# A change to a kernel

A Trainium2 kernel in raw Bass. Each change is traced through the code before it is run; then its result is given, and at the end why.

## The inputs

From the reference program:

~~~python
D_MODEL = 1024
BATCH = 1
SEQ = 512
DEPTH = 2
GRID_W = 64
CTX_LEN = 256
N_MIXERS = 2
D_FF = 4 * D_MODEL
N_MOD = 6
NORM_EPS = 1e-6
MLA_HEADS = 8
MLA_NOPE = 128
MLA_ROPE = 64
MLA_V = 128
MLA_Q_RANK = 384
MLA_KV_RANK = 256
ROPE_BASE = 10000.0
Q_BLOCK = 128
GLA_HEADS = 4
GLA_DK = D_MODEL // 2 // GLA_HEADS
GLA_DV = D_MODEL // GLA_HEADS
GLA_GATE_RANK = 16
GLA_TAU = 16.0
GLA_CHUNK = 64
N_MIXERS_2 = 4
DN_ALPHA = (2.0 * DEPTH) ** 0.25
DN_BETA = (8.0 * DEPTH) ** -0.25
LN_EPS = 1e-5
GDN_HEADS = 8
GDN_DK = D_MODEL // GDN_HEADS
GDN_DV = D_MODEL // GDN_HEADS
GDN_CONV = 4
GDN_CHUNK = 64
RET_HEADS = 4
RET_DK = D_MODEL // RET_HEADS
RET_DV = 2 * D_MODEL // RET_HEADS
RET_CHUNK = 128
RET_ROPE_BASE = 10000.0
GMLP_CHUNK = 128
GMLP_WIDTH = 2 * D_MODEL
GMLP_GROUPS = 8
SB_HEADS = 16
SB_DH = D_MODEL // SB_HEADS
SB_BLOCK = 128
FFN_HIDDEN = ((8 * D_MODEL // 3 + 255) // 256) * 256
FFN_CONV = 3
F32 = jnp.float32
_drawn_inputs = setup_inputs
def setup_inputs(seed=0):
    out = dict(first_inputs(seed))
    for name, value in second_inputs(seed + 1).items():
        if name != "x":
            out[name + "_2"] = value
    return out
def setup_inputs(seed=0):
    import zlib
    import numpy as np
    out = dict(_drawn_inputs(seed))
    spreads = {}
    factors = {'mla_g_q': 8.0,
     'mla_g_kv': 5.35,
     'gla_b_gate': 3.069,
     'gla_g_o': 51.139,
     'cond_b_2': 34.928,
     'ada_b_2': 4.539,
     'ffn_conv_b_2': 8.0,
     'gdn_norm_w_2': 21.352}
    for name, (base, spread) in spreads.items():
        noise = np.random.default_rng([zlib.crc32(name.encode()), seed]).standard_normal(out[name].shape)
        drawn = base * np.exp(spread * noise) if base else spread * noise
        out[name] = jnp.asarray(drawn.astype(out[name].dtype))
    for name, factor in factors.items():
        out[name] = (out[name] * factor).astype(out[name].dtype)
    return out
~~~

## The kernel

This version passes the check below. Parts that the changes do not touch are left out, as marked.

~~~python
import numpy as np
import concourse.bass as bass
from concourse import mybir
from contextlib import ExitStack
ACT = mybir.ActivationFunctionType
ALU = mybir.AluOpType
F32 = mybir.dt.float32
F32R = mybir.dt.float32r
U32 = mybir.dt.uint32
XY = mybir.AxisListType.XY
P = 128
D = 1024
DB = D // P
CTX, SEQ = 256, 512
T = CTX + SEQ
# ... lines 16 to 18 left out
HID = 2816
HIDB = HID // P
MLA_H, NOPE, ROPE, Q_RANK, KV_RANK = 8, 128, 64, 384, 256
# ... lines 22 to 25 left out
QT, KT = T // P, T // P
LT = SEQ // P
LEVELS = [1, 2, 4, 8, 16, 32, 64]
VEC = {}
# ... lines 30 to 61 left out
GROUP0, UNIT0, GROUPS, UNITS, SPLIT0 = {}, {}, {}, {}, {}
# ... lines 63 to 76 left out
MOD_N = 512
MOD_CHUNKS = 6 * D // MOD_N
# ... lines 79 to 89 left out
NORMS = {}
# ... lines 91 to 96 left out
    NORMS[_s] = (_k, _b, _n)
    _b += _n
ADDED = ("y0", "y1", "y0m", "y1m")
class Steps:
    def __init__(self, eng, sem):
        self.eng, self.sem, self.n, self.it, self.per, self.local = eng, sem, 0, None, 0, 0
    def did(self, ins):
        ins.then_inc(self.sem, 1)
        if self.it is None:
            self.n += 1
        else:
            self.local += 1
    def settle(self, but=0):
        v = self.n - but if self.it is None else self.it * self.per + (self.n + self.local - but)
        self.eng.wait_ge(self.sem, v)
    def enter(self, it, per):
        self.it, self.per, self.local = it, per, 0
    def leave(self, iterations):
        assert self.local == self.per, (self.local, self.per)
        self.n, self.it = self.n + iterations * self.per, None
def first_and_second_block(nc, A, out):
    ctx = ExitStack()
    with ctx:
        def sb(name, shape, dt=F32):
            return ctx.enter_context(nc.sbuf_tensor(name, shape, dt))
        def sem(name):
            return ctx.enter_context(nc.semaphore(name))
# ... lines 124 to 129 left out
        xT = sb("xT", [P, DB, T])
        base_tab = sb("base_tab", [P, 2 * P])
        ident, ones = base_tab[:, 0:P], base_tab[:, P:2 * P]
# ... lines 133 to 136 left out
        dcol = sb("dcol", [P, 4, 4, DB, 2])
        ln_col = sb("ln_col", [P, 3, 2, DB])
        eps = sb("eps", [P, 2])
        sq = sb("sq", [P, 2, T])
        rstd = sb("rstd", [P, T])
# ... lines 142 to 172 left out
        sc = ctx.enter_context(nc.psum_tensor("sc", [P, 2, 2, 512], F32))
        at = [0]
# ... lines 175 to 186 left out
        at[0] = 0
        o_tok = carve(LT, D)
        at[0] = 0
        split_parts = carve(3, DB, T)
        y_mlp = carve(DB, T)
        relu = sq
        at[0] = 0
        y_mla = carve(DB, T)
        at[0] = 0
        y_gla = carve(DB, SEQ)
        at[0] = 0
        hid2 = carve(HIDB, SEQ)
        at[0] = 2 * HIDB * SEQ
# ... lines 200 to 202 left out
        at[0] = 0
# ... lines 204 to 220 left out
        at[0] = 0
# ... lines 222 to 231 left out
        at[0] = at_q
        g_kEt = carve(2, 5 * P)
        at[0] = at_S
# ... lines 235 to 240 left out
        at[0] = 3 * DB * T
# ... lines 242 to 249 left out
        at[0] = G_OUT_AT
        g_out = carve(DB, SEQ)
        at[0] = 0
# ... lines 253 to 273 left out
        at[0] = D_OUT_AT
        d_out = carve(GDN_H, SEQ)
        at[0] = 0
# ... lines 277 to 314 left out
        acc_ready = sem("acc_ready")
# ... lines 316 to 321 left out
        ada_done, mod_ready = sem("ada_done"), sem("mod_ready")
        mod_loaded = [sem(f"mod_loaded{s}") for s in range(max(MOD_SLOTS))]
        mod_used = [sem(f"mod_used{s}") for s in range(max(MOD_SLOTS))]
        mod_summed = sem("mod_summed")
# ... lines 326 to 328 left out
        n_sq, n_used = sem("n_sq"), sem("n_used")
        n_std = sem("n_std")
# ... lines 331 to 336 stand in the diff
        p_inv = sem("p_inv")
        relu_free = sem("relu_free")
# ... lines 339 to 357 left out
        def unit(stage, j):
            return acc[:, (UNIT0[stage] + j) % 2]
# ... lines 360 to 373 left out
        def parts(s, k, n):
# ... lines 375 to 394 left out
        def finished(eng, stage, it, j):
            eng.wait_ge(acc_ready, UNIT0[stage] + j + 1 + it * UNITS[stage])
        def emptied(eng, stage, it, j):
            u = UNIT0[stage] + j
            eng.wait_ge(acc_free[u % 2], u // 2 + 1 + it * (UNITS[stage] // 2))
        def claim(eng, stage, it, j):
            u = UNIT0[stage] + j
            if u >= 2:
# ... lines 403 to 408 stand in the diff
            t, r, _ = VEC[name]
            return cols[:, t, r + i:r + i + 1]
        def vec(name, i, n):
            t, r, _ = VEC[name]
            return cols[:, t, r + i:r + i + n]
        def dyncol(name, i):
            t, r, _ = VEC[name]
# ... lines 416 to 418 left out
        def level(l, e, it, heads=12):
# ... lines 420 to 422 left out
        def piece(phase, it, p, by=1):
# ... lines 424 to 428 left out
        def loop_piece(it, p, by=1):
# ... lines 430 to 447 left out
        def _(sp):
# ... lines 449 to 457 left out
            def blocks(w):
# ... lines 459 to 523 left out
            def ffn(i):
# ... lines 525 to 528 left out
                wv, nk = blocks(A["ffn_down_2"][i]), HIDB // 2
# ... lines 530 to 548 left out
        def _(pool):
# ... lines 550 to 552 left out
            for p in range(FIRST_PIECES):
                i, k = divmod(p, DB)
                pool.wait_ge(mod_used[p % FIRST_SLOTS], first_piece(p))
                pool.dma_start(first_w[p % FIRST_SLOTS],
                               w[:, k, 2 * D + i * MOD_N:2 * D + (i + 1) * MOD_N]).then_inc(mod_loaded[p % FIRST_SLOTS], 16)
            with pool.Fori(0, MLA_H // 2) as it:
                for p in range(FIRST_LOOP):
                    s = p % FIRST_SLOTS
                    pool.wait_ge(mod_used[s], loop_piece(it, p))
                    if p < DB:
                        pool.dma_start(first_w[s], w[:, p, bass.ds(it * MOD_N + (2 * D + FIRST_CHUNKS * MOD_N), MOD_N)]).then_inc(mod_loaded[s], 16)
                    else:
                        k = 2 * (p - DB)
# ... lines 566 to 571 stand in the diff
                with pool.Fori(0, MOD_CHUNKS // per) as it:
                    for p in range(MOD_PIECES[phase]):
                        i, k = divmod(p, DB)
                        s = p % MOD_SLOTS[phase]
                        pool.wait_ge(mod_used[s], piece(phase, it, p))
                        pool.dma_start(mod_w[s], w[:, k, bass.ds(it * (per * MOD_N) + i * MOD_N, MOD_N)]).then_inc(mod_loaded[s], 16)
        @block.tensor
        def _(pe):
            def group(stage, it, j, k, n):
# ... lines 581 to 590 left out
            def block_ready(k, after):
                if after is not None:
                    pe.wait_ge(h_ready, after + k + 1)
# ... lines 594 to 603 left out
            def square_sum(name, n, blocks=None):
                _, b0, nb = NORMS[name]
                for b in blocks or range(nb):
                    pe.wait_ge(n_sq, b0 + b + 1)
                    s = sq[:, (b0 + b) % 2]
                    if n == T:
                        for h in range(2):
                            last = pe.matmul(sc[:, 0, h, 0:HALF], ones, s[:, h * HALF:(h + 1) * HALF],
                                             start=b == 0, stop=b == nb - 1)
                    else:
                        last = pe.matmul(sc[:, 0, 0, 0:n], ones, s[:, 0:n], start=b == 0, stop=b == nb - 1)
                    last.then_inc(n_used, 1)
            def added_sum(name, n, begins=False):
                _, b0, nb = NORMS[name]
                for i, (done, count) in enumerate(((n_used, b0 + nb - 1), (n_sq, b0 + nb))):
                    pe.wait_ge(done, count)
                    if n == T:
                        for h in range(2):
                            begun[0], begins = begins, False
                            last = mm(sc[:, 0, h, 0:HALF], ones, sq[:, i, h * HALF:(h + 1) * HALF], i == 0, i == 1)
# ... lines 624 to 634 stand in the diff
            n = vec_rows[0]
            pe.transpose(acc[:, 1, 1, 0:n], vrow[0:n, 0, :], ident[0:n, 0:n]).then_inc(first_turned, 1)
# ... lines 637 to 682 left out
            def mod_sum(phase, it, i, nv):
                p, per = i * DB + DB - 1, MOD_N // P
                pe.wait_ge(mod_used[p % MOD_SLOTS[phase]], piece(phase, it, p) + 1)
                for m in range(per):
                    for v in range(nv):
                        c = MOD_AT + (i * per + m) * nv + v
                        last = pe.matmul(mod_psum[:, bass.ds(it * (MOD_PIECES[phase] // DB * per * nv) + c, 1)],
                                         mod_acc[:, i % 2, v, m * P:(m + 1) * P], ones[:, 0:1], start=True, stop=True)
                last.then_inc(mod_summed, 1)
# ... lines 692 to 716 left out
            with pe.Fori(0, MLA_H // 2) as it:
# ... lines 718 to 752 left out
                def turn(n):
                    nk = 2 if n % QT < 2 else KT
# ... lines 755 to 760 left out
                def weigh(n):
                    e, nk = n // QT, 2 if n % QT < 2 else KT
# ... lines 763 to 793 left out
                        last = mm(o, w[a][:, k, m:m + rows], b, start and i == 0, stop and i == 2)
                return last
# ... lines 796 to 803 stand in the diff
                        for v in range(2):
                            claim(pe, stage, 0, v)
                        for v, k in turns(nk):
# ... lines 807 to 815 left out
                    if j % per == 0:
                        w = split_group(stage, 0, j // per, nk, per * P)
                    claim(pe, stage, 0, j)
                    for k in range(nk):
                        if j == 0:
# ... lines 821 to 828 stand in the diff
            def input_split(k, before):
                pe.wait_ge(x_split, before + k + 1)
# ... lines 831 to 991 left out
            for j in range(2):
                claim(pe, "gdn_gate", 0, j)
                linear(unit("gdn_gate", j), w_ab, 8 * j, seq_h, SEQ, DB, rows=GDN_H,
                       after=32 if j == 0 else None).then_inc(acc_ready, 1)
# ... lines 996 to 1019 left out
            def gdn_pair(it, final):
# ... lines 1021 to 1133 left out
                for e in range(2):
                    last = pe.matmul(unit(S, 27)[:, e, :], ones, sq[:, e, 0:SEQ], start=True, stop=True)
                last.then_inc(acc_ready, 1)
# ... lines 1137 to 1143 stand in the diff
                    for j in range(2):
                        w = split_group(up, it, j, DB, 256)
# ... lines 1146 to 1155 left out
                        for b in range(2):
                            if i == 0 and b == 1:
                                mod_sum(2, it, 0, 1)
                            for k in range(DB):
                                if b == 0 and k == DB // 2:
                                    second_half(up, it, j)
# ... lines 1162 to 1171 stand in the diff
                            if k % nk == nk // 2:
                                second_half(S, it, g)
                            if j == 0 and k % 2 == 0:
                                pe.wait_ge(h2_split, HIDB // 2 * i + k // 2 + 1)
# ... lines 1176 to 1188 stand in the diff
                    w = split_group(S, it, j, DB, 256)
                    claim(pe, S, it, u)
# ... lines 1191 to 1240 left out
                for b in range(4):
                    last = pe.matmul(unit(S, 10)[:, 0, :], ones, r_o[:, b, :], start=b == 0, stop=b == 3)
                last.then_inc(acc_ready, 1)
                claim(pe, S, it, 11)
                for b in range(4):
# ... lines 1246 to 1257 stand in the diff
                    pe.wait_ge(o_moved, t - 1)
                for b in range(DB):
                    last = pe.transpose(flat(sc[:, t % 2])[:, b * P:(b + 1) * P],
                                        xT[:, b, CTX + t * P:CTX + (t + 1) * P], ident)
                last.then_inc(o_turned, 1)
        @block.scalar
        def _(act):
# ... lines 1265 to 1269 left out
            def squares(name, src, n, ready=None):
                _, b0, nb = NORMS[name]
                for b in range(nb):
                    if ready is not None:
                        ready(b)
                    if name in ADDED:
                        act.wait_ge(n_used, b0 + (b if b != 1 else 0))
                    elif b0 + b >= 2:
                        act.wait_ge(n_used, b0 + b - 1)
                    f(squared(name, b)[:, 0:n], src(b), ACT.Square).then_inc(n_sq, 1)
            def deviation(name, n, width, e=0):
                k, b0, nb = NORMS[name]
                act.wait_ge(n_used, b0 + nb)
                i, o = (sc[:, 0, :, 0:HALF], halves(rstd)) if n == T else (sc[:, 0, 0, 0:n], rstd[:, 0:n])
                st.did(f(o, i, ACT.Ln, scale=1.0 / width, bias=eps[:, e:e + 1]))
                st.settle()
                f(o, o, ACT.Exp, scale=-0.5).then_inc(n_std, 1)
# ... lines 1287 to 1292 left out
            def affine(l, q, n, mul0, split=False):
                for b in range(DB):
                    act.wait_ge(n_mul, mul0 + b + 1)
                    if n == T:
                        f(hT[:, b, 0:CTX], hT[:, b, 0:CTX], ACT.Identity, scale=dcol[:, l, q, b, 1:2],
                          bias=mod[:, l, 24 * (q // 2) + b, 1:2])
                    f(hT[:, b, CTX:T], hT[:, b, CTX:T], ACT.Identity, scale=dcol[:, l, q, b, 0:1],
                      bias=mod[:, l, 24 * (q // 2) + b, 0:1]).then_inc(h_ready, 1)
                    if split:
                        high_input(n, b, mul0)
            def modulate(l, q, x0):
                for b in range(DB):
                    act.wait_ge(x_ready, x0 + b + 1)
                    f(hT[:, b, CTX:T], xT[:, b, CTX:T], ACT.Identity, scale=dcol[:, l, q, b, 0:1],
                      bias=mod[:, l, 24 * (q // 2) + b, 0:1]).then_inc(h_ready, 1)
            def modulate_normed(i, mul0, h0, holes):
                for b in range(DB):
                    act.wait_ge(n_mul, mul0 + b + 1)
                    f(hT[:, b, CTX:T], xT[:, b, CTX:T], ACT.Identity, scale=ln_col[:, i, 0, b:b + 1],
                      bias=ln_col[:, i, 1, b:b + 1]).then_inc(h_ready, 1)
                    high_input(SEQ, b, h0, holes)
            def layer_norm_out(l, i, mul0):
                for b in range(DB):
                    act.wait_ge(n_mul, mul0 + b + 1)
                    f(xT[:, b, CTX:T], xT[:, b, CTX:T], ACT.Identity, scale=col("ln_g_2", (2 * l + i) * DB + b),
                      bias=col("ln_b_2", (2 * l + i) * DB + b)).then_inc(x_ready, 1)
            def x_at(b0, seq=False):
                return lambda b: act.wait_ge(x_ready, b0 + b + 1)
            def y_at(stage):
                def at(b):
# ... lines 1323 to 1353 left out
            scale = (NOPE + ROPE) ** -0.5
            S = "mla_pair"
            with act.Fori(0, MLA_H // 2) as it:
                def turned(n):
                    nk = 2 if n % QT < 2 else KT
# ... lines 1359 to 1365 left out
                for n in range(2 * QT):
# ... lines 1367 to 1371 left out
                    f(o, i, ACT.Exp, bias=small[:, n % 2, 1:2], scale=scale,
                      accum_out=small[:, n % 2, 2:3]).then_inc(p_exp, 1)
                    if n:
                        turned(n - 1)
# ... lines 1376 to 1393 stand in the diff
                    hi = x_lo[:, b, :] if stage == "mla_out" else x[0][2]
                    f(hi, src[b], ACT.Copy).then_inc(o_high, 1)
            def mlp(i, n):
                S = f"mlp{i}"
                def quarter(it, final):
                    for u in range(16):
                        if u % 2 == 0 and u < 14:
                            high_weights(S, it, u // 2 + 1)
                        elif u == 14 and not final:
                            high_weights(S, it + 1, 0)
                        if u < 8:
                            finished(act, S, it, u)
                            act.wait_ge(relu_free, it * 8 + (32 * i + u + 1))
                            r = relu[:, u % 2, 0:n]
                            if n == T:
                                free(f(halves(r), unit(S, u)[:, :, 0:HALF], ACT.Relu), S, u)
                            else:
                                free(f(r, unit(S, u)[:, 0, 0:n], ACT.Relu), S, u)
                            emptied(act, S, it, u)
                            f(r, r, ACT.Square).then_inc(hid_square, 1)
                            act.wait_ge(hid_square, it * 8 + (32 * i + u + 1))
                            f(hid_hi[:, u, 0:n], r, ACT.Copy).then_inc(hid_high, 1)
# ... lines 1416 to 1429 left out
            x_seq = lambda b: xT[:, b, CTX:T]
# ... lines 1431 to 1512 left out
            per = 5
# ... lines 1514 to 1555 left out
            with act.Fori(0, GDN_H // 2) as it:
# ... lines 1557 to 1578 left out
                for j, y in ((1, d_U), (2, d_Y)):
                    emptied(act, S, it, j)
                    f(y, y, ACT.Exp, scale=-0.5).then_inc(d_len, 1)
# ... lines 1582 to 1584 left out
                f(d_ET, d_ET, ACT.Exp).then_inc(d_exp, 1)
# ... lines 1586 to 1591 left out
                for l in range(1, 7):
# ... lines 1593 to 1595 left out
                    if l == 2:
                        finished(act, S, it, 9)
                        f(d_v, d_gcR, ACT.Exp).then_inc(d_exp, 1)
# ... lines 1599 to 1605 left out
                f(sq[:, :, 0:SEQ], d_o, ACT.Square).then_inc(d_sq, 1)
                finished(act, S, it, 27)
# ... lines 1608 to 1616 stand in the diff
                    high_weights(up, it, 1)
                    finished(act, up, it, 0)
                    act.wait_ge(f_conv, it * 1 + (HIDB // 2 * i + i + 1))
                    free(f(gpad[:, :, 2:SEQ + 2], unit(up, 0), ACT.Copy), up, 0)
                    act.wait_ge(f_conv, it * 1 + (HIDB // 2 * i + i + 2))
# ... lines 1622 to 1627 left out
                    f(hid2_hi[:, bass.ds(it * 2, 2), :], hid2[:, bass.ds(it * 2, 2), :], ACT.Copy).then_inc(h2_high, 1)
# ... lines 1629 to 1631 left out
                pair(HIDB // 2 - 1, True)
                functions(LN_EXP)
            act.wait_ge(d_done, GDN_H // 2 + 1)
# ... lines 1635 to 1650 stand in the diff
            S = "ret_head"
            def ret_head(it, final):
                for i in range(2):
                    high_weights(S, it, 1 + i)
# ... lines 1655 to 1670 left out
                for b in range(4):
# ... lines 1672 to 1675 left out
                    f(r_sqr[:, b, :], r_o[:, b, :], ACT.Square).then_inc(r_sq, 1)
# ... lines 1677 to 1679 left out
                f(rstd[:, 0:SEQ], rstd[:, 0:SEQ], ACT.Exp, scale=-0.5).then_inc(r_dev, 1)
            with act.Fori(0, RET_H - 1) as it:
                ret_head(it, False)
            ret_head(RET_H - 1, True)
            act.wait_ge(r_done, RET_H + 1)
            out_highs("ret_out", [r_out[:, b, :] for b in range(2 * DB)])
# ... lines 1686 to 1699 stand in the diff
            st = Steps(dve, dve_step)
            tt, ts, stt, cp = dve.tensor_tensor, dve.tensor_scalar, dve.scalar_tensor_tensor, dve.tensor_copy
            MUL, ADD, SUB, MIN, MAX = ALU.mult, ALU.add, ALU.subtract, ALU.min, ALU.max
            def deviation_of(name):
                k, _, _ = NORMS[name]
                dve.wait_ge(n_std, k + 1)
            def add_square(name, b, n):
                _, b0, _ = NORMS[name]
                dve.wait_ge(n_sq, b0 + b + 1)
                if b > 1:
                    dve.wait_ge(n_used, b0 + b)
                tt(sq[:, 0, 0:n], sq[:, 0, 0:n], sq[:, 1, 0:n], ADD).then_inc(n_used, 1 if b > 1 else 2)
            def over_deviation(out, n, x0=None, holes=False):
                for b in range(DB):
                    tt(out[:, b, T - n:T], xT[:, b, T - n:T], rstd[:, 0:n], MUL).then_inc(n_mul, 1)
                    if x0 is not None and b >= 2:
                        low_input(n, b - 2, x0, holes)
                if x0 is not None:
                    low_input(n, DB - 2, x0, holes)
                    low_input(n, DB - 1, x0, holes)
# ... lines 1720 to 1753 left out
            def modulation(l, i0, i1, nv, src=None):
# ... lines 1755 to 1779 left out
            def mod_piece(phase, it, p, vs):
                i, k = divmod(p, DB)
                s = p % MOD_SLOTS[phase]
                if k == 0:
                    dve.wait_ge(mod_summed, MOD_CHUNKS * phase + max(i - (i > 0), 0) + 1 + it * (MOD_PIECES[phase] // DB))
                else:
                    dve.wait_ge(mod_used[(p - 1) % MOD_SLOTS[phase]], piece(phase, it, p - 1) + 1)
                dve.wait_ge(mod_loaded[s], piece(phase, it, p, 16))
                for j, v in enumerate(vs):
                    a = mod_acc[:, i % 2, j, :]
                    if k == 0:
                        ins = ts(a, mod_w[s], cs[:, k, v:v + 1], None, MUL)
                    else:
                        ins = stt(a, mod_w[s], cs[:, k, v:v + 1], a, MUL, ADD)
                ins.then_inc(mod_used[s], 1)
# ... lines 1795 to 1802 left out
            def between(p):
# ... lines 1804 to 1870 left out
            scale = (NOPE + ROPE) ** -0.5
# ... lines 1872 to 1919 left out
            def out_lows(stage, src):
                for b in range(len(src)):
# ... lines 1922 to 1924 left out
                    tt(lo, src[b], hi.bitcast(F32), SUB).then_inc(o_split, 1)
# ... lines 1926 to 1937 left out
            def split_weights(stage, it, j):
                s = (GROUP0[stage] + j) % 2
                n = half_cols(stage, j)
                for h in range(2):
                    c = slice(h * n, (h + 1) * n)
                    dve.wait_ge(w_high, half_group(stage, it, j, h))
                    tt(w_lo[s][:, c], wring[s][:, c], w_hi[s][:, c].bitcast(F32), SUB).then_inc(w_split, 1)
            def low_input(n, b, x0, holes=False):
                dve.wait_ge(x_high, x0 + b + 1)
                if holes:
                    tt(in_two(x_lo[:, b, CTX:T]), in_two(hT[:, b, CTX:T]), x_hole(b).bitcast(F32), SUB).then_inc(x_split, 1)
                    return
                hi = x_hi[:, b, :] if n == T else x_hi_seq[:, b, :]
                tt(x_lo[:, b, T - n:T], hT[:, b, T - n:T], hi.bitcast(F32), SUB).then_inc(x_split, 1)
# ... lines 1952 to 1957 stand in the diff
                            mod_piece(i, it, 2 * u, ((0, 1), (2,))[i])
                        if u % 2 == 0 and u < 14:
                            split_weights(S, it, u // 2 + 1)
                        elif u == 14 and not last:
                            split_weights(S, it + 1, 0)
                        if u < 8:
                            dve.wait_ge(hid_high, it * 8 + (32 * i + u + 1))
                            tt(hid_lo[:, u, 0:n], relu[:, u % 2, 0:n], hid_hi[:, u, 0:n].bitcast(F32),
                               SUB).then_inc(relu_free, 1)
                        else:
                            finished(dve, S, it, u)
                            if n == T:
                                y = halves(y_mlp[:, u - 8, :])
                                ins = tt(y, y, unit(S, u)[:, :, 0:HALF], ADD)
                            else:
                                y = y_mlp[:, u - 8, 0:n]
                                ins = tt(y, y, unit(S, u)[:, 0, 0:n], ADD)
                            free(ins, S, u)
                            for b in {13: (1, 2, 3, 4), 14: (5, 6)}.get(u, ()) if last else ():
                                add_square(f"y{i}m", b, n)
                        if 2 * u < MOD_PIECES[i]:
                            mod_piece(i, it, 2 * u + 1, ((0, 1), (2,))[i])
# ... lines 1980 to 1982 left out
                dve.wait_ge(mod_summed, 1 + MOD_CHUNKS * (i + 1))
                modulation(i + 1, 0, 6, 2 - i)
                dve.wait_ge(mod_ready, 3 + i)
            split_weights("mla_out", 0, 0)
            out_lows("mla_out", [attn[:, b, :] for b in range(MLA_H)])
# ... lines 1988 to 1994 stand in the diff
            for j in range(2):
                split_weights("gla_head", 0, j)
            dve.wait_ge(gate1_high, 1)
            tt(gate1_lo[:, :, :], gate1, gate1_hi[:, :, :].bitcast(F32), SUB).then_inc(gate1_split, 1)
# ... lines 1999 to 2109 left out
            per = 18
# ... lines 2111 to 2118 left out
            split_weights("gla_out", 0, 0)
            out_lows("gla_out", [g_out[:, b, :] for b in range(DB)])
# ... lines 2121 to 2127 stand in the diff
            residual("y1m", SEQ, 1, 3, y_mlp[:, :, 0:SEQ])
            finished(dve, "gdn_gate", 0, 0)
# ... lines 2130 to 2137 left out
            dve.tensor_tensor_scan(d_row[:, 1, :], keep128[0:GDN_H, :], rstd[0:GDN_H, 0:SEQ], 0.0, MUL, ADD).then_inc(d_rows, 1)
# ... lines 2139 to 2146 left out
            tt(d_col[:, 3], gl, d_col[:, 1], SUB).then_inc(d_glr, 1)
# ... lines 2148 to 2157 left out
            with dve.Fori(0, GDN_H // 2) as it:
# ... lines 2159 to 2271 left out
                dve.wait_ge(d_len, it * 3 + 3)
                st.did(stt(d_o, d_o, col("gdn_norm_w", 0), d_Y, MUL, MUL))
# ... lines 2274 to 2340 stand in the diff
                    def pieces(p0):
                        for p in range(p0, p0 + 4 if i == 0 else p0):
                            mod_piece(2, it, p, (2,))
# ... lines 2344 to 2364 left out
                    dve.wait_ge(f_silu, it * 1 + (HIDB // 2 * i + 1))
# ... lines 2366 to 2368 left out
                    dve.wait_ge(h2_high, it * 1 + (HIDB // 2 * i + 1))
                    tt(wide_lo[:, bass.ds(it * 2, 2), :], h, hid2_hi[:, bass.ds(it * 2, 2), :].bitcast(F32), SUB).then_inc(h2_split, 1)
# ... lines 2371 to 2373 left out
                st.leave(HIDB // 2 - 1)
                pair(HIDB // 2 - 1, True)
# ... lines 2376 to 2389 stand in the diff
            tcos, tsin = r_tab[:, 0, :], r_tab[:, 1, :]
            S = "ret_head"
            def ret_head(it, final):
                for i in range(2):
# ... lines 2394 to 2403 left out
                    tt(ob, ob, r_tmp[:, 1, :], ADD).then_inc(r_rotd, 1)
# ... lines 2405 to 2440 left out
            with dve.Fori(0, RET_H - 1) as it:
                st.enter(it, 9)
                ret_head(it, False)
            st.leave(RET_H - 1)
# ... lines 2445 to 2456 stand in the diff
                cp(o_tok[:, t, :], flat(sc[:, t % 2])).then_inc(o_moved, 1)
def tables():
# ... lines 2459 to 2479 left out
    last = np.zeros((P, P), f)
# ... lines 2481 to 2497 left out
def kernel(**inputs):
# ... lines 2499 to 2506 left out
    for name, a in given.items():
        arrays[f"in_{name}"] = a
        A[name] = nc.dram_tensor(f"in_{name}", a.shape, _mybir.dt.from_np(a.dtype), kind="ExternalInput").ap()
# ... lines 2510 to 2513 left out
~~~

## The check

Each version is built for the chip and then run in the instruction-level simulator with its race detector on. The run must end, and the outputs must be finite and agree with the reference within bounds. A version can fail by a data race, a semaphore race, a deadlock, NaN or inf, wrong values, a read of memory that it has not written, or a refusal by the build. The simulator fills memory that was never written with NaN and refuses most reads of bytes that still belong to an earlier tile.

## Change 1, to the kernel above

~~~diff
--- before.py
+++ after.py
@@ -331,6 +331,8 @@
         n_mul, h_ready = sem("n_mul"), sem("h_ready")
         n_mean, n_cent = sem("n_mean"), sem("n_cent")
         x_added = sem("x_added")
+        d_squared, n_var = sem("d_squared"), sem("n_var")
+        y_cleared = sem("y_cleared")
         lat_ready, krope_ready = sem("lat_ready"), sem("krope_ready")
         qrope_ready, s_ready = sem("qrope_ready"), sem("s_ready")
         p_max, p_exp, p_ready = sem("p_max"), sem("p_exp"), sem("p_ready")
@@ -403,6 +405,10 @@
                 eng.wait_ge(acc_free[u % 2], u // 2 + it * (UNITS[stage] // 2))
         def free(ins, stage, j):
             ins.then_inc(acc_free[(UNIT0[stage] + j) % 2], 1)
+        sums = sq.rearrange("p a n -> p (a n)")[:, 0:3 * SEQ].rearrange("p (a n) -> p a n", a=3)
+        x_total, sq_total = sums[:, 0, :], sums[:, 1, :]
+        def ln_square(b):
+            return sums[:, 2, :] if b % 2 == 0 else rstd[:, 0:SEQ]
         def squared(name, b):
             return sq[:, min(b, 1)] if name in ADDED else sq[:, (NORMS[name][1] + b) % 2]
         def col(name, i):
@@ -566,6 +572,9 @@
                         pool.dma_start(first_w[s].rearrange("p (k n) -> p k n", k=2),
                                        cw[:, k:k + 2, bass.ds(it * 256, 256)]).then_inc(mod_loaded[s], 16)
             for phase, ready in enumerate((16, 32, 40)):
+                if phase < 2:
+                    pool.wait_ge(acc_ready, UNIT0[("mla_out", "gla_out")[phase]] + DB)
+                    pool.memset(y_mlp[:, :, 0:(T, SEQ)[phase]], 0.0).then_inc(y_cleared, 1)
                 w = A["ada_w" if phase == 0 else "ada_w_2"][(phase + 1) % 2].rearrange("(k p) n -> p k n", p=P)
                 pool.wait_ge(n_mul, ready)
                 per = MOD_PIECES[phase] // DB
@@ -624,11 +633,20 @@
                     else:
                         last = pe.matmul(sc[:, 0, 0, 0:n], ones, sq[:, i, 0:n], start=i == 0, stop=i == 1)
                 last.then_inc(n_used, 1)
-            def mean_sum(stage, i):
-                pe.wait_ge(x_added, i + 1)
-                pe.matmul(sc[:, 0, 1, :], ones, sq[:, 0, 0:SEQ], start=True, stop=False)
+            def first_mean(i):
+                pe.wait_ge(x_added, 2 * i + 1)
+                pe.matmul(sc[:, 0, 1, :], ones, x_total, start=True, stop=True).then_inc(n_mean, 1)
+            def begin_sums(name, i):
+                pe.wait_ge(n_cent, DB * (i + 1))
+                pe.wait_ge(x_added, 2 * i + 2)
+                pe.matmul(sc[:, 0, 1, :], ones, x_total, start=True, stop=False)
+                pe.wait_ge(n_used, NORMS[name][1] + DB - 1)
+                pe.matmul(sc[:, 0, 0, :], ones, sq_total, start=True, stop=False)
+            def end_sums(name, stage, i):
                 emptied(pe, stage, *divmod(DB - 1, UNITS[stage]))
                 pe.matmul(sc[:, 0, 1, :], ones, xT[:, DB - 1, CTX:T], start=False, stop=True).then_inc(n_mean, 1)
+                pe.wait_ge(n_sq, NORMS[name][1] + DB)
+                pe.matmul(sc[:, 0, 0, :], ones, ln_square(DB - 1), start=False, stop=True).then_inc(n_used, 1)
             seq_h = lambda k: hT[:, k, CTX:T]
             all_h = lambda k: hT[:, k, :]
             pe.wait_ge(first_in, 16 * (1 + len(first_sources)))
@@ -796,8 +814,10 @@
             def turns(nk):
                 together = [(v, k) for k in range(nk - 2) for v in range(2)]
                 return together + [(v, k) for v in range(2) for k in range(nk - 2, nk)]
-            def out_proj(stage, nk, per, squares=None):
+            def out_proj(stage, nk, per, squares=None, norm=None):
                 for j in range(8):
+                    if norm and j == 3:
+                        first_mean(norm[1])
                     if per == 2 and j == 0:
                         w = split_group(stage, 0, 0, nk, per * P)
                         begun[0] = stage != "gla_out"
@@ -821,8 +841,12 @@
                             pe.wait_ge(o_split, OUT0[stage] + k + 1)
                         if j % per == 0 and k == nk // 2:
                             second_half(stage, 0, j // per)
+                        if norm and j == DB - 1 and k == nk - 2:
+                            begin_sums(*norm)
                         last = split_product(unit(stage, j), w, (j % per) * P, k, out_parts(stage, k), k == 0, k == nk - 1)
                     last.then_inc(acc_ready, 1)
+                if norm:
+                    end_sums(norm[0], stage, norm[1])
                 if squares:
                     added_sum(*squares)
             out_proj("mla_out", DB, 2, ("y0", T))
@@ -1137,7 +1161,7 @@
             with pe.Fori(0, GDN_H // 2 - 1) as it:
                 gdn_pair(it, False)
             gdn_pair(GDN_H // 2 - 1, True)
-            out_proj("gdn_out", DB, 2)
+            out_proj("gdn_out", DB, 2, norm=("ln0", 0))
             def ffn(i):
                 up = f"ffn{i}_up"
                 with pe.Fori(0, HIDB // 2) as it:
@@ -1162,10 +1186,17 @@
                                 last = split_product(unit(up, j)[:, b:b + 1], w, b * P, k, hole_parts(k), k == 0, k == DB - 1)
                         last.then_inc(acc_ready, 1)
                 S, nk = f"ffn{i}_down", HIDB // 2
-                with pe.Fori(0, 4) as it:
+                norm = f"ln{i}f"
+                for it in range(4):
                     for j in range(2):
+                        if (it, j) == (1, 1):
+                            first_mean(2 * i + 1)
+                        if i == 0 and (it, j) == (2, 1):
+                            mod_sum(2, MOD_CHUNKS - 1, 0, 1)
                         claim(pe, S, it, j)
                         for k in range(HIDB):
+                            if (it, j, k) == (3, 1, HIDB - 2):
+                                begin_sums(norm, 2 * i + 1)
                             g = 2 * j + k // nk
                             if k % nk == 0:
                                 w = split_group(S, it, g, nk, P)
@@ -1176,13 +1207,8 @@
                             last = split_product(unit(S, j), w, 0, k % nk, [(0, SEQ, hid2_hi[:, k, :], wide_lo[:, k, :])],
                                                  k == 0, k == HIDB - 1)
                         last.then_inc(acc_ready, 1)
-                if i == 0:
-                    mod_sum(2, MOD_CHUNKS - 1, 0, 1)
-            mean_sum("gdn_out", 0)
-            square_sum("ln0", SEQ)
+                end_sums(norm, S, 2 * i + 1)
             ffn(0)
-            mean_sum("ffn0_down", 1)
-            square_sum("ln0f", SEQ)
             S = "ret_head"
             with pe.Fori(0, RET_H) as it:
                 def columns_of(j, u, first=False):
@@ -1246,12 +1272,8 @@
                     pe.wait_ge(r_sq, it * 4 + b + 1)
                     last = pe.matmul(unit(S, 11)[:, 0, :], ones, r_sqr[:, b, :], start=b == 0, stop=b == 3)
                 last.then_inc(acc_ready, 1)
-            out_proj("ret_out", 2 * DB, 1)
-            mean_sum("ret_out", 2)
-            square_sum("ln1", SEQ)
+            out_proj("ret_out", 2 * DB, 1, norm=("ln1", 2))
             ffn(1)
-            mean_sum("ffn1_down", 3)
-            square_sum("ln1f", SEQ)
             pe.wait_ge(x_ready, 64)
             for t in range(LT):
                 if t >= 2:
@@ -1376,18 +1398,12 @@
                     act.wait_ge(p_inv, it * 12 + n + 1)
                     f(prob[:, n % 2, 0:w], prob[:, n % 2, 0:w], ACT.Copy, scale=small[:, n % 2, 3:4]).then_inc(p_ready, 1)
                 turned(2 * QT - 1)
-            def high_weights(stage, it, j):
+            def high_weights(stage, it, j, parts=(0, 1)):
                 s = loaded(act, stage, it, j)
                 n = half_cols(stage, j)
-                for h in range(2):
+                for h in parts:
                     c = slice(h * n, (h + 1) * n)
                     f(w_hi[s][:, c], wring[s][:, c], ACT.Copy).then_inc(w_high, 1)
-            def down_highs(stage):
-                for j in range(1, 4):
-                    high_weights(stage, 0, j)
-                with act.Fori(0, 3) as it:
-                    for j in range(4):
-                        high_weights(stage, it + 1, j)
             def out_highs(stage, src):
                 for b in range(len(src)):
                     x = out_parts(stage, b)
@@ -1608,9 +1624,35 @@
                 free(f(d_Y, unit(S, 27), ACT.Ln, scale=1.0 / P, bias=eps[:, 0:1]), S, 27)
                 emptied(act, S, it, 27)
                 f(d_Y, d_Y, ACT.Exp, scale=-0.5).then_inc(d_len, 1)
-            def layer_norm(name, x0):
-                squares(name, x_seq, SEQ, lambda b: act.wait_ge(n_cent, x0 - 32 + b + 1))
-                deviation(name, SEQ, D, 1)
+            def ln_squares(name, i, stage, blocks):
+                _, b0, _ = NORMS[name]
+                for b in blocks:
+                    if b < 3:
+                        act.wait_ge(n_cent, DB * i + b + 1)
+                    else:
+                        emptied(act, stage, *divmod(b, UNITS[stage]))
+                    if b >= 2:
+                        act.wait_ge(n_used, b0 + b - 1)
+                    f(ln_square(b), xT[:, b, CTX:T], ACT.Square).then_inc(n_sq, 1)
+            def ln_deviation(name, i, between=None):
+                act.wait_ge(n_mean, 2 * i + 2)
+                f(x_total, sc[:, 0, 1, :], ACT.Square, scale=D ** -0.5).then_inc(d_squared, 1)
+                if between:
+                    high_weights(*between, (0,))
+                act.wait_ge(n_var, i + 1)
+                st.did(f(rstd[:, 0:SEQ], sums[:, 2, :], ACT.Ln, scale=1.0 / D, bias=eps[:, 1:2]))
+                st.settle()
+                f(rstd[:, 0:SEQ], rstd[:, 0:SEQ], ACT.Exp, scale=-0.5).then_inc(n_std, 1)
+                if between:
+                    high_weights(*between, (1,))
+            def down_highs(i, follows):
+                stage, name, n = f"ffn{i}_down", f"ln{i}f", 2 * i + 1
+                at = {9: (0, 1), 10: (2, 3), 12: (4,), 14: (5,)}
+                for g in range(1, 16):
+                    ln_squares(name, n, stage, at.get(g, ()))
+                    high_weights(stage, *divmod(g, 4))
+                ln_squares(name, n, stage, (6, 7))
+                ln_deviation(name, n, follows)
             def ffn(i):
                 up = f"ffn{i}_up"
                 def pair(it, final):
@@ -1635,16 +1677,18 @@
             high_weights("gdn_out", 0, 0)
             out_highs("gdn_out", [d_out[:, b, :] for b in range(GDN_H)])
             for j in range(1, 4):
+                if j == 3:
+                    ln_squares("ln0", 0, "gdn_out", (0, 1, 2))
                 high_weights("gdn_out", 0, j)
+            ln_squares("ln0", 0, "gdn_out", (3, 4, 5))
             high_weights("ffn0_up", 0, 0)
-            layer_norm("ln0", 32)
+            ln_squares("ln0", 0, "gdn_out", (6, 7))
+            ln_deviation("ln0", 0)
             act.wait_ge(ln_cols, 1)
             modulate_normed(0, 32, 40, True)
             ffn(0)
             layer_norm_out(0, 0, 32)
-            down_highs("ffn0_down")
-            high_weights("ret_head", 0, 0)
-            layer_norm("ln0f", 40)
+            down_highs(0, ("ret_head", 0, 0))
             const(r_tab[:, :, :], A["tab_ret"].rearrange("p (a n) -> p a n", a=6), rtab_in)
             act.wait_ge(ln_cols, 3)
             modulate_normed(1, 40, 48, False)
@@ -1686,14 +1730,16 @@
             high_weights("ret_out", 0, 1)
             layer_norm_out(0, 1, 40)
             for j in range(2, 8):
+                ln_squares("ln1", 2, "ret_out", {5: (0, 1, 2), 6: (3,), 7: (4,)}.get(j, ()))
                 high_weights("ret_out", 0, j)
+            ln_squares("ln1", 2, "ret_out", (5,))
             high_weights("ffn1_up", 0, 0)
-            layer_norm("ln1", 48)
+            ln_squares("ln1", 2, "ret_out", (6, 7))
+            ln_deviation("ln1", 2)
             modulate_normed(2, 48, 56, True)
             ffn(1)
             layer_norm_out(1, 0, 48)
-            down_highs("ffn1_down")
-            layer_norm("ln1f", 56)
+            down_highs(1, None)
             layer_norm_out(1, 1, 56)
         @block.vector
         def _(dve):
@@ -1952,6 +1998,7 @@
             def mlp(i, n):
                 S = f"mlp{i}"
                 dve.wait_ge(e_ready, 1)
+                dve.wait_ge(y_cleared, i + 1)
                 def quarter(it, last):
                     for u in range(16):
                         if 2 * u < MOD_PIECES[i]:
@@ -1988,7 +2035,6 @@
             split_weights("mla_out", 0, 1)
             out_y("mla_out", T, y_mla, "y0")
             residual("y0", T, 0, 1, y_mla)
-            dve.memset(y_mlp[:, :, :], 0.0)
             split_weights("mlp0", 0, 0)
             normed("h0m", T, 0)
             mlp(0, T)
@@ -2121,7 +2167,6 @@
             split_weights("gla_out", 0, 1)
             out_y("gla_out", SEQ, y_gla, "y1")
             residual("y1", SEQ, 1, 1, y_gla)
-            dve.memset(y_mlp[:, :, 0:SEQ], 0.0)
             split_weights("mlp1", 0, 0)
             normed("h1m", SEQ, DB * 2)
             mlp(1, SEQ)
@@ -2274,67 +2319,89 @@
                 st.settle()
                 tt(d_out[:, bass.ds(it * 2, 2), :], d_o, d_z, MUL).then_inc(d_done, 1)
             st.leave(GDN_H // 2)
-            def add_residual(stage, l, q, loop, x0, phase=None):
-                total = sq[:, 0, 0:SEQ]
+            def add_residual(stage, l, q, x0, name, i, before, after, phase=None):
+                _, b0, _ = NORMS[name]
+                x = lambda b: xT[:, b, CTX:T]
+                def center(b):
+                    stt(x(b), sc[:, 0, 1, :], -1.0 / (2 * P), x(b), MUL, ADD).then_inc(n_cent, 1)
+                def add_squares(b):
+                    dve.wait_ge(n_sq, b0 + b + 1)
+                    if b == 1:
+                        tt(sq_total, ln_square(0), ln_square(1), ADD).then_inc(n_used, 2)
+                    else:
+                        dve.wait_ge(n_used, b0 + b)
+                        tt(sq_total, sq_total, ln_square(b), ADD).then_inc(n_used, 1)
+                def splits(groups):
+                    for group in groups:
+                        split_weights(*group)
                 dve.wait_ge(x_ready, x0)
-                if not loop:
-                    for j in range(8):
-                        if j >= 2:
-                            emptied(dve, stage, 0, j - 1)
+                for j in range(DB):
+                    splits(before.get(j, ()))
+                    at = divmod(j, UNITS[stage])
+                    if j >= 3:
+                        dve.wait_ge(n_cent, DB * i + j + 1)
+                    finished(dve, stage, *at)
+                    free(stt(x(j), unit(stage, at[1])[:, 0, :], dcol[:, l, q, j, 0:1], x(j), MUL, ADD), stage, at[1])
+                    emptied(dve, stage, *at)
+                    if j == 1:
+                        tt(x_total, x(0), x(1), ADD).then_inc(x_added, 1)
+                    elif j == 2:
+                        dve.wait_ge(n_mean, 2 * i + 1)
+                        for b in range(4):
+                            center(b)
+                    elif 3 <= j < 7:
+                        center(j + 1)
+                        if j == 3:
+                            dve.wait_ge(n_cent, DB * i + 3)
+                            ins = tt(x_total, x(2), x(3), ADD)
+                        else:
                             st.settle()
-                            ins = tt(total, xT[:, 0, CTX:T] if j == 2 else total, xT[:, j - 1, CTX:T], ADD)
-                            if j < 7:
-                                st.did(ins)
-                            else:
-                                ins.then_inc(x_added, 1)
-                        finished(dve, stage, 0, j)
-                        free(stt(xT[:, j, CTX:T], unit(stage, j)[:, 0, :], dcol[:, l, q, j, 0:1], xT[:, j, CTX:T], MUL, ADD), stage, j)
-                        if stage == "ret_out" and j < 6:
-                            split_weights(stage, 0, j + 2)
-                        elif stage == "gdn_out" and j in (2, 4):
-                            split_weights(stage, 0, j // 2 + 1)
-                    return
-                st.did(dve.memset(total, 0.0))
+                            ins = tt(x_total, x_total, x(j), ADD)
+                        if j < 6:
+                            st.did(ins)
+                        else:
+                            ins.then_inc(x_added, 1)
+                    for b in {3: (1,), 4: (2,), 5: (3,), 6: (5,)}.get(j, ()):
+                        add_squares(b)
+                    splits(after.get(j, ()))
+                    for b in {5: (4,), 6: (6,)}.get(j, ()):
+                        add_squares(b)
+                    if phase and j == 5:
+                        dve.wait_ge(mod_summed, 1 + MOD_CHUNKS * (phase + 1))
+                        modulation(phase + 1, 0, 6, 1)
+                        dve.wait_ge(mod_ready, 3 + phase)
+            def layer_norm(name, i, x0=None, holes=False, follows=None):
+                _, b0, _ = NORMS[name]
+                def center(b):
+                    st.did(stt(xT[:, b, CTX:T], sc[:, 0, 1, :], -1.0 / D, xT[:, b, CTX:T], MUL, ADD))
+                dve.wait_ge(n_mean, 2 * i + 2)
+                dve.wait_ge(d_squared, i + 1)
+                dve.wait_ge(n_used, b0 + DB)
+                tt(sums[:, 2, :], sc[:, 0, 0, :], x_total, SUB).then_inc(n_var, 1)
+                for b in range(3):
+                    center(b)
+                if follows:
+                    split_weights(*follows)
+                deviation_of(name)
+                for b in range(DB):
+                    if b + 3 < DB:
+                        center(b + 3)
+                    st.settle(min(3, DB - 1 - b))
+                    tt(xT[:, b, CTX:T], xT[:, b, CTX:T], rstd[:, 0:SEQ], MUL).then_inc(n_mul, 1)
+                    if x0 is not None and b >= 2:
+                        low_input(SEQ, b - 2, x0, holes)
+                if x0 is not None:
+                    low_input(SEQ, DB - 2, x0, holes)
+                    low_input(SEQ, DB - 1, x0, holes)
+            def down_residual(i, l, x0):
+                stage = f"ffn{i}_down"
+                if i == 0:
+                    for p in range(DB):
+                        mod_piece(2, MOD_CHUNKS - 1, p, (2,))
                 split_weights(stage, 0, 1)
-                if phase:
-                    for p in range(DB):
-                        mod_piece(phase, MOD_CHUNKS - 1, p, (2,))
-                def quarter(it, last):
-                    for j in range(2):
-                        if j == 0:
-                            split_weights(stage, it, 2)
-                        elif not last:
-                            split_weights(stage, it + 1, 0)
-                        finished(dve, stage, it, j)
-                        x = xT[:, bass.ds(it * 2 + j, 1), CTX:T]
-                        free(stt(x, unit(stage, j)[:, 0:1, :], dcol[:, l, q, bass.ds(it * 2 + j, 1), 0], x, MUL, ADD), stage, j)
-                        if j == 0:
-                            split_weights(stage, it, 3)
-                        elif not last:
-                            split_weights(stage, it + 1, 1)
-                        if j == 0 or not last:
-                            emptied(dve, stage, it, j)
-                            st.settle()
-                            ins = tt(total.unsqueeze(1), total.unsqueeze(1), x, ADD)
-                            if last:
-                                ins.then_inc(x_added, 1)
-                            else:
-                                st.did(ins)
-                with dve.Fori(0, 3) as it:
-                    st.enter(it, 2)
-                    quarter(it, False)
-                st.leave(3)
-                quarter(3, True)
-                if phase:
-                    dve.wait_ge(mod_summed, 1 + MOD_CHUNKS * (phase + 1))
-                    modulation(phase + 1, 0, 6, 1)
-                    dve.wait_ge(mod_ready, 3 + phase)
-            def layer_norm(name, i, x0=None, holes=False):
-                dve.wait_ge(n_mean, i + 1)
-                for b in range(DB):
-                    stt(xT[:, b, CTX:T], sc[:, 0, 1, :], -1.0 / D, xT[:, b, CTX:T], MUL, ADD).then_inc(n_cent, 1)
-                deviation_of(name)
-                over_deviation(xT, SEQ, x0, holes)
+                before = {b: [(stage, *divmod(2 * b + 2, 4))] for b in range(7)}
+                after = {b: [(stage, *divmod(2 * b + 3, 4))] for b in range(7)}
+                add_residual(stage, l, 3, x0, f"ln{i}f", 2 * i + 1, before, after, 2 if i == 0 else None)
             def ffn(i):
                 up = f"ffn{i}_up"
                 def pair(it, last):
@@ -2376,14 +2443,13 @@
             split_weights("gdn_out", 0, 0)
             out_lows("gdn_out", [d_out[:, b, :] for b in range(GDN_H)])
             split_weights("gdn_out", 0, 1)
-            add_residual("gdn_out", 2, 1, False, 32)
-            split_weights("ffn0_up", 0, 0)
+            add_residual("gdn_out", 2, 1, 32, "ln0", 0, {},
+                         {2: [("gdn_out", 0, 2)], 4: [("gdn_out", 0, 3)], 6: [("ffn0_up", 0, 0)]})
             layer_norm("ln0", 0, DB * 3, True)
             dve.memset(gpad[:, :, 0:2], 0.0).then_inc(f_conv, 1)
             ffn(0)
-            add_residual("ffn0_down", 2, 3, True, 40, 2)
-            split_weights("ret_head", 0, 0)
-            layer_norm("ln0f", 1, DB * 4)
+            down_residual(0, 2, 40)
+            layer_norm("ln0f", 1, DB * 4, False, ("ret_head", 0, 0))
             dve.memset(r_tmp[:, :, 0:1], 0.0).then_inc(r_done, 1)
             dve.wait_ge(r_done, 1)
             dve.wait_ge(rtab_in, 16)
@@ -2445,12 +2511,13 @@
             ret_head(RET_H - 1, True)
             out_lows("ret_out", [r_out[:, b, :] for b in range(2 * DB)])
             split_weights("ret_out", 0, 1)
-            add_residual("ret_out", 3, 1, False, 48)
-            split_weights("ffn1_up", 0, 0)
+            after = {j: [("ret_out", 0, j + 2)] for j in range(6)}
+            after[6] = [("ffn1_up", 0, 0)]
+            add_residual("ret_out", 3, 1, 48, "ln1", 2, {}, after)
             layer_norm("ln1", 2, DB * 5, True)
             dve.memset(gpad[:, :, 0:2], 0.0).then_inc(f_conv, 1)
             ffn(1)
-            add_residual("ffn1_down", 3, 3, True, 56)
+            down_residual(1, 3, 56)
             layer_norm("ln1f", 3)
             for t in range(LT):
                 dve.wait_ge(o_turned, t + 1)
~~~

### Trace

1. Hunks in order.
- Semaphores `d_squared`, `n_var`, `y_cleared` are new.
- `sums` views `sq` as three [P,512] slots: `x_total`, `sq_total`, and a slot shared with `rstd` through `ln_square`.
- Pool clears `y_mlp` in phases 0 and 1 after `acc_ready`; the two DVE memsets go and `mlp` waits `y_cleared`.
- PE: `mean_sum` becomes `first_mean`, `begin_sums`, `end_sums` on banks `sc[:,0,1]` and `sc[:,0,0]`. `out_proj` takes `norm`. The down loop is unrolled in Python and `mod_sum` moves to (2,1).
- ACT: `high_weights` takes `parts`; `ln_squares`, `ln_deviation` and a new `down_highs` interleave squares with weight copies.
- DVE: `add_residual` and `layer_norm` are rewritten, `down_residual` is new, and the calls follow.

2. Space. `sq` is [P,2,768], so 1536 elements; `0:3*SEQ` is 1536. `sums` fits exactly and nothing is allocated but three semaphores.

3. Arithmetic. `center` subtracts `sc[:,0,1]/(2*P)`, the sum of blocks 0 and 1 over their 256 channels. After that those two blocks sum to zero, so the second total may omit them. It takes x(2)+x(3) at j=3, x(4), x(5), x(6), and block 7 comes straight from `xT` in `end_sums`. Centering blocks 3 to 7 before their residual is linear, hence equal. The variance sum is `sc[:,0,0]` minus (sum)²/D, since ACT squares with scale D^-0.5; Ln then scales by 1/D. `layer_norm` removes the remaining mean by -1/D. The values agree with a layer norm.

4. Counts per norm. `n_cent`: four at j=2, one at each of j=3..6, 8 in all, matching `DB * (i + 1)`. `x_added`: 2, `n_mean`: 2, `d_squared`, `n_var`: 1. `n_sq`: 8. `n_used`: DVE adds 2 then five ones (b0+7), PE adds the eighth after waiting for b0+7. DVE and PE increments cannot swap. The next norm's base is unchanged.

5. Can a square slot be overwritten early? Square 2 rewrites `sums[:,2]` after `n_used` b0+1; the count jumps from b0 to b0+2 with the first add, so block 0 has been read. Square 3 rewrites `rstd` at b0+2, same add. Square 4 waits b0+3, which is add 2; square 7 waits b0+6, which is add 5, the reader of the previous `rstd`. Add b waits `n_used` b0+b, covering the read of `sq_total` just written. Each reuse is held.

6. DVE read-after-write on one engine. The Trainium skill's Vector page says the drain does not make this safe. x(0)+x(1) follows `emptied` for both. Center(2) follows `emptied` of 2. Residual j>=3 waits `n_cent` 8i+j+1. `x_total` at j=3 waits `n_cent` 8i+3 and `emptied`; j=4..6 use `st.settle()`. In `layer_norm`, b=0 has four centers issued and settles all but 3, so center 0 is done; b=4 leaves 5,6,7; b=7 settles all. Nothing is left unordered there.

7. PSUM banks. `first_mean` writes `sc[:,0,1]`; DVE reads after `n_mean`. `begin_sums` rewrites it only at `n_cent` 8(i+1), after the last `center`. ACT reads it for `d_squared`; DVE waits that before its own centers, so the two never read the bank together. PE may still be finishing `sc[:,0,0]`, another bank. DVE reads that after `n_used` b0+8. `tt(sums[:, 2, :], sc[:, 0, 0, :], x_total, SUB)` has one PSUM input, which is legal. The two open groups sit in different banks, so neither start flag disturbs the other.

8. `mod_sum` at (2,1): does `mod_psum` share `sc[:,0,1]`? Its definition is left out. In the earlier code DVE ran `modulation`, reading it, right after releasing `x_added`, while PE could write `sc[:,0,1]`; the passing version would have collided there. Its overlap cannot be settled from printed lines, but that order points to another bank.

9. Deadlock, `gdn_out`. Units 0,1 done, DVE releases `x_added` 1; PE finishes unit 2, then runs `first_mean` before unit 3. DVE j=2 centers and splits group 2, whose high ACT made before its squares. ACT square 2 needs add 1 at j=3, which needs unit 3 of group 1: available. Group 3's high then follows, before the split at j=4. At j=6 DVE needs squares 5 and 6; square 6 needs unit 6 emptied and add 4 from j=5. The `ffn0_up` high precedes square 6 and follows square 5, and DVE orders add 5, split, add 6 by `after`... at j=6 add 5 precedes the split and add 6 comes after `before`-style splits of unit 7 would, which do not exist here. PE in unit 7 at k=6 then sees b0+7. No cycle.

10. Down stage. Unit t uses groups 2t and 2t+1. DVE j=3 splits 8, then add 1 needs squares 0,1, placed before high 9 and after high 8. j=4: split 10 needs squares 2,3, which need add 1 and unit 3 emptied, both past. j=5: split 12 needs square 4 (unit 4 emptied, add 2). Add 4 follows. j=6: split 14 needs square 5 (add 3); split 15, then add 6 with square 6 after high 15. Unit 7 has groups 14,15 split before k=20. `modulation` at j=5 needs `mod_sum` before unit 5, already passed by PE. Its pieces run first in `down_residual` and depend on Pool and an `up`-stage sum only.

11. `ret_out`, per=1: squares 0,1,2 precede high 5. DVE j=3 makes add 1 before split 5, and high 4 came earlier. High 7 waits square 4, which needs add 2 from j=4; split 7 is at j=5. Consistent to the end.

12. `ln_deviation` with `between`: ACT emits half 0, waits `n_var`, emits `n_std`, then half 1. DVE issues the `n_var` subtraction before `split_weights(*follows)`, so the split's second half, which ACT emits after `n_var`, arrives without waiting on the split or anything DVE issues after it. `rstd` is overwritten by Ln after PE's read, through `n_used`, then `n_var`.

13. Pool memset. It waits all eight `mla_out` or `gla_out` units, so operands of that projection in those bytes have been consumed, and producers before them. `n_mul` 16 and 32 come later, so no cycle; SBUF memset is legal on Pool. DVE's first accumulation waits `y_cleared` i+1. The overlays at `3 * DB * T` are partly left out; their use belongs to the mixer stage before the projection.

14. Correction to step 9's wording on j=6: the printed order is add 5, split of `ffn0_up`, add 6; the conclusion stands.

15. Weighing: no fault was found. The riskiest access is the Pool clear of `y_mlp`, closed for its consumer by `dve.wait_ge(y_cleared, i + 1)`; next is reuse of `rstd` as a square slot, closed by `act.wait_ge(n_used, b0 + b - 1)`. The remaining doubt lies in omitted overlays and `mod_psum`. The forecast is a pass.

Verdict before the run: it passes the check (chance of passing: 80 in 100).

### Result

The version passed the check. It also gave the right result on a Trainium2 chip.

## Why change 1 passed

A near version failed with a data race:

~~~text
RaceCondition: Single-core race (core 0)
READ(xT) without proper synchronization with prior op WRITE(xT) which is DVE instruction #1933, but this READ is only synchronized with DVE instructions through #1929.
Prior Instruction I-14065 : DVE TensorScalarPtr out=[dt.float32@xT_set+2560:[[6144, 128], [1, 512]]] in=[dt.float32@sc_set+512:[[2048, 128], [1, 512]], -0.00390625, dt.float32@xT_set+2560:[[6144, 128], [1, 512]]] op0=AluOpType.mult reverse0=False op1=AluOpType.add reverse1=False apply_transpose=False is_tensor_scalar_addr=False is_scalar_tensor_tensor=True is_tensor_tensor_scan=False negate_second_output=False  update:S[n_cent]++1
[cut]
~~~

From that version to this one:

~~~diff
--- before.py
+++ after.py
@@ -2339,4 +2339,6 @@
                     splits(before.get(j, ()))
                     at = divmod(j, UNITS[stage])
+                    if j >= 3:
+                        dve.wait_ge(n_cent, DB * i + j + 1)
                     finished(dve, stage, *at)
                     free(stt(x(j), unit(stage, at[1])[:, 0, :], dcol[:, l, q, j, 0:1], x(j), MUL, ADD), stage, at[1])
~~~

The easiest place to break is the residual of blocks 3 to 7, because `center(b)` has already rewritten those blocks on the same engine. At j=2 `emptied` is passed before the four centers are issued, so it cannot cover `center(3)`. The near version lacked `dve.wait_ge(n_cent, DB * i + j + 1)`.

Its message fits. The prior write is at `xT_set+2560`, which is 3·768+256, the sequence part of block 3. The factor -0.00390625 is -1/(2·128), and the update is `n_cent`. Writer #1933 against a reader synchronized through #1929 leaves four instructions uncovered, as many as the centers of j=2. The cut message does not name the reader; the first read of block 3 after `center(3)` is the block 3 residual `stt`, and the added wait stands directly before it.

With the line, j=3 waits for 8i+4, the count after `center(3)`. Trips j=4 to 7 wait for 8i+5 to 8i+8, each reached by the center issued one trip earlier.

The deciding rule is in the message, which demands synchronization with the prior write. The Trainium skill's VectorE page agrees that the drain does not make a same-engine read-after-write safe; its stale reads were measured between two consecutive operations, while here the operations of a `split_weights` stand between. The chip run of the passing version was right; no chip run of the near version is shown.

The trace in hindsight. The forecast was right. Step 6 decided it: "Residual j>=3 waits n_cent 8i+j+1" is the very line whose absence made the near version race. Step 8 rested on a left-out definition, `mod_psum`, and an inference from the older order of reads. Step 13 left the overlays under `y_mlp` open. The simulator pass shows no race reported from either in this build, and the chip run gave right results; neither displays the unseen layout.

To carry over. When a block is rewritten early so that a later step updates it in place on VectorE, check that the later read follows a wait that covers the rewrite, such as one on a count raised by that rewrite or by a VectorE compute instruction after it, or an explicit drain; a wait passed before the rewrite was issued does not cover it.
